# A change to a kernel

A Trainium2 kernel in raw Bass. Each change is traced through the code before it is run; then its result is given, and at the end why.

## The inputs

From the reference program:

~~~python
D_MODEL = 2048
BATCH = 1
SEQ = 128
DEPTH = 1
DEC_BATCH = 1
DEC_SEQ = 256
PAST_LEN = 128
GRID_W = 64
EPS = 1e-6
F32 = jnp.float32
SSD_HEADS = 16
SSD_HEADDIM = 64
SSD_INNER = SSD_HEADS * SSD_HEADDIM
SSD_GROUPS = 4
D_STATE = 64
CONV_W = 5
CHUNK = 128
XBC_DIM = SSD_INNER + 2 * SSD_GROUPS * D_STATE
N_HEADS = 16
KV_HEADS = 4
HEAD_DIM = 64
ATTN_INNER = N_HEADS * HEAD_DIM
KV_INNER = KV_HEADS * HEAD_DIM
Q_BLOCK = 128
ROPE_THETA = 10000.0
POOL_GROUPS = 4
POOL_INNER = 1024
POOL_GROUP_DIM = POOL_INNER // POOL_GROUPS
POOL_WINDOWS = (2, 4, 8, 16)
N_BRANCHES = 3
N_EXPERTS = 16
N_EXPERT_GROUPS = 4
EXPERTS_PER_GROUP = N_EXPERTS // N_EXPERT_GROUPS
TOP_K = 2
D_FF = 512
IN_SPLITS = (SSD_INNER, XBC_DIM, SSD_HEADS, SSD_HEADS, ATTN_INNER, KV_INNER, KV_INNER, POOL_INNER)
D_IN = SSD_INNER + XBC_DIM + 2 * SSD_HEADS + ATTN_INNER + 2 * KV_INNER + POOL_INNER + N_BRANCHES * D_MODEL
kernel_name = 'hybrid_dit_prefix_step'
~~~

The reference program's inputs, by name, type and shape:

~~~text
x_prompt: float32 [1, 128, 2048]
x_sample: float32 [1, 256, 2048]
cache_k: float32 [1, 1, 128, 4, 64]
cache_v: float32 [1, 1, 128, 4, 64]
state_ssd_fwd: float32 [1, 1, 16, 64, 64]
state_ssd_bwd: float32 [1, 1, 16, 64, 64]
c: float32 [1, 2048]
c_ctx: float32 [2048]
w_ada: float32 [1, 2048, 12288]
b_ada: float32 [1, 12288]
norm_mix: float32 [1, 2048]
norm_ffn: float32 [1, 2048]
w_in: float32 [1, 2048, 11296]
conv_w: float32 [1, 5, 1536]
conv_b: float32 [1, 1536]
a_log: float32 [1, 2, 16]
dt_bias: float32 [1, 2, 16]
d_skip: float32 [1, 16]
ssd_norm: float32 [1, 1024]
q_norm: float32 [1, 64]
k_norm: float32 [1, 64]
pool_w: float32 [1, 4, 256, 256]
pool_scale: float32 [1, 1024]
w_ssd_out: float32 [1, 1024, 2048]
w_attn_out: float32 [1, 1024, 2048]
w_pool_out: float32 [1, 1024, 2048]
w_out: float32 [1, 2048, 2048]
w_router: float32 [2048, 16]
b_router: float32 [16]
w_gate_ff: float32 [1, 16, 2048, 512]
w_up_ff: float32 [1, 16, 2048, 512]
w_down_ff: float32 [1, 16, 512, 2048]
norm_final: float32 [2048]
~~~

## The kernel

This version passes the check below. Parts that the changes do not touch are left out, as marked.

~~~python
import contextlib
import concourse.bass as bass
from concourse import mybir
from concourse.bass import ds
import numpy as np
F32 = mybir.dt.float32
F32R = mybir.dt.float32r
I32 = mybir.dt.int32
ACT = mybir.ActivationFunctionType
ALU = mybir.AluOpType
AX = mybir.AxisListType.X
P = 128
D = 2048
KB = D // P
T_CTX, T_LAT, T_PAST = 128, 256, 128
# ... lines 16 to 25 left out
TILE = 1024
R = 6
W = 3
LEAD = 2
ADA_BODY = KB // 2
ADA_FIRST, ADA_CHUNKS = 2 * D // 512, 6 * D // 512
ADA_START = [0, 4, 1, 5, 2, 6, 3, 7]
MIX_AT = [27, 28, 30, 31, 36, 38, 40, 42, 52, 53, 55, 57]
SSD_BLOCKS, ATT_BLOCKS, POOL_BLOCKS = 20, 12, 8
MERGE_TILES = 3 * KB
# ... lines 36 to 38 left out
        self.eng, self.sem, self.n = eng, sem, 0
# ... lines 40 to 44 left out
    def chain(self, ins):
        self.did(ins)
        self.wait()
# ... lines 48 to 50 left out
    for _ in range(3):
        st.chain(nc.vector.tensor_tensor(t, y, y, ALU.mult))
        st.chain(nc.vector.scalar_tensor_tensor(out=t, in0=t, scalar=-0.5, in1=v, op0=ALU.mult, op1=ALU.mult))
        st.chain(nc.vector.scalar_tensor_tensor(out=y, in0=t, scalar=1.5, in1=y, op0=ALU.add, op1=ALU.mult))
class Net:
    def __init__(self, nc, io):
        self.nc, self.io = nc, io
# ... lines 58 to 60 left out
        self.ident = sb("ident", [P, P], F32)
        self.ones = sb("ones", [P, P], F32)
        self.mods = sb("mods", [P, 96, 2], F32)
# ... lines 64 to 69 left out
        self.hhi = sb("hhi", [P, KB, T], F32R)
        self.hlo = sb("hlo", [P, KB, T], F32R)
        self.merged_at = self.at
        self.merged = sb("merged", [P, KB, T], F32)
        self.raw = sb("raw", [P, R, TILE], F32)
        self.whi = sb("whi", [P, W, TILE], F32R)
        self.wlo = sb("wlo", [P, W, TILE], F32R)
        self.arena = self.at
        self.bank = [nc.alloc_psum_tensor(f"bank{i}", [P, 512], F32) for i in range(8)]
        self.landed = [nc.alloc_semaphore(f"tile_landed{i}") for i in range(R)]
        self.hi_done = nc.alloc_semaphore("tile_hi_done")
# ... lines 81 to 91 stand in the diff
        assert self.at <= self.top, (name, self.at - self.top)
        return t
    def keep_top(self, name, shape, dt):
        self.top -= (int(np.prod(shape[1:])) * 4 + 31) // 32 * 32
        return self.nc.alloc_sbuf_tensor_at(name, shape, dt, offset=self.top)
    def steps(self, dve):
        self.dve_steps.eng = dve
        return self.dve_steps
    def sem(self, name):
# ... lines 101 to 140 stand in the diff
    for c in pattern:
        kind = "ada" if c == "a" else "own"
        order.append((kind, n[kind]))
# ... lines 144 to 184 stand in the diff
            if t % 2 == 0:
                pe.wait_ge(N.evac, i * 2 + (N.blk0 + t // 2 + 1))
            N.pe_tile(pe, i, 4, t, N.bank[t // 2][:, 0:T], N.hhi, N.hlo, 8 * (t % 2), KB)
# ... lines 188 to 197 left out
    for _ in range(slots):
        yield
class Scan(Side):
    STEPS = 30
    def __init__(self, N):
        self.N = N
        S, keep, sem = N.S, N.keep, N.sem
# ... lines 205 to 208 left out
        after, N.at = N.at, S["xs_at"]
        S["hi"] = self.ohi = keep("ssd_out_hi", [P, 8, T], F32R)
        S["lo"] = self.olo = keep("ssd_out_lo", [P, 8, T], F32R)
        N.at = max(N.at, after)
# ... lines 213 to 224 left out
        N.at = csb_at
        self.dv, self.du, self.ds, self.dq, self.dp, self.dr, self.dsp = [
            keep("dt_" + n, [32, T], F32) for n in ("v", "u", "s", "q", "p", "r", "sp")]
        N.at = S["ptl_at"] = csb_at
        S["v"] = keep("v_heads", [P, 2, T], F32)
        N.at = N.merged_at
# ... lines 231 to 252 left out
    def rows(self, g):
        return slice(64 * (g % 2), 64 * (g % 2) + 64)
    def sp(self, sp):
        io = self.N.io
# ... lines 257 to 283 left out
    def pe(self, pe):
        N, B, nc = self.N, self.N.bank, self.N.nc
# ... lines 286 to 311 left out
        def turn(n):
# ... lines 313 to 321 left out
            if d == 0:
                rows, gg = self.rows(g), g // 2
# ... lines 324 to 368 left out
        N, B, A = self.N, self.N.bank, self.N.nc.scalar.activation
# ... lines 370 to 421 left out
        for _ in range(3):
# ... lines 423 to 428 left out
    def dve(self, dve, st):
        N, B, V = self.N, self.N.bank, self.N.nc.vector
# ... lines 431 to 449 left out
        st.chain(V.scalar_tensor_tensor(out=dp[:, :], in0=dp[:, :], scalar=1.0, in1=ds_[:, :], op0=ALU.add, op1=ALU.mult))
        dve.wait_ge(self.s_v, 1)
        st.chain(V.tensor_scalar(dv[:, :], dv[:, :], 0.0, None, ALU.max))
        V.scalar_tensor_tensor(out=dsp[:, :], in0=dp[:, :], scalar=2.0, in1=dv[:, :], op0=ALU.mult, op1=ALU.add)\
# ... lines 454 to 457 left out
        V.scalar_tensor_tensor(out=cstok[:, :, :], in0=dttok[:, :, :], scalar=-1.0,
                               in1=self.aexp[:, :].unsqueeze(1).to_broadcast([P, NCH, 32]), op0=ALU.mult, op1=ALU.mult)\
# ... lines 460 to 470 left out
        for n, (g, d) in enumerate(self.steps):
            ec, xd, xdd, s1 = self.parts(n)
            rows, gg = self.rows(g), g // 2
            hs = slice(16 * d + 4 * g, 16 * d + 4 * g + 4)
            row = csb[:, n % 2]
# ... lines 476 to 522 left out
        for _ in range(3):
# ... lines 524 to 534 left out
        for b in range(8):
            dve.wait_ge(self.s_ohi, b + 1)
            V.scalar_tensor_tensor(out=self.olo[:, b, :], in0=z[:, b, :], scalar=0.5, in1=self.ohi[:, b, :].bitcast(F32),
                                   op0=ALU.mult, op1=ALU.subtract).then_inc(self.s_olo, 1)
            if b == 3:
                yield
# ... lines 541 to 550 stand in the diff
    S["z"] = N.keep("ssd_z", [P, 8, T], F32)
    S["xs_at"], N.at = N.at, N.arena
# ... lines 553 to 558 left out
    N.at = S["xs_at"] - 4 * (PADW - 4) * 4
    acc = N.keep("conv_sums", [P, 2, PADW - 4], F32)
    th = N.keep("conv_tanh", [P, 2, PADW - 4], F32)
    N.at = S["q_at"]
    wdh = N.keep("w_dt_hi", [P, KB, P], F32R)
    wdl = N.keep("w_dt_lo", [P, KB, P], F32R)
    N.at = S["btok_at"]
# ... lines 566 to 570 left out
    csilu = N.keep("cond_silu", [P, KB, 2], F32)
    assert N.at <= S["btok_at"] + 6144
# ... lines 573 to 587 stand in the diff
    B = N.bank
    with nc.Block() as block:
        @block.sync
        def _(sp):
            sp.dma_start(cond[:, :, :], io.cond).then_inc(loaded, 16)
            for n in range(4):
                N.load(sp, n)
            sp.dma_start(N.ident[:, :], io.ident).then_inc(consts_in, 16)
            sp.dma_start(N.gains[:, :, :], io.gains).then_inc(consts_in, 16)
            sp.dma_start(bada[:, :], io.b_ada).then_inc(consts_in, 16)
            for n in range(4, R):
                N.load(sp, n)
            for n in range(R, tiles + R):
                if n in (10, 13, 16, 19):
                    b = (n - 10) // 3
                    sp.dma_start(xt[:, 4 * b:4 * b + 4, :], io.x[:, 4 * b:4 * b + 4, :]).then_inc(x_in, 16)
                if n == tiles:
                    sp.dma_start(wdt[:, :, :], io.w_dt).then_inc(s_ld, 16)
                    sp.dma_start(cw[:, :, :], io.conv).then_inc(s_ld, 16)
                N.load(sp, n)
            beside = scan.sp(sp)
            for n in range(tiles + R, tiles + 2 * blocks + R):
                N.load(sp, n)
                next(beside, None)
            for _ in beside:
                pass
# ... lines 614 to 620 stand in the diff
            nc.gpsimd.memset(pad[:, :, :], 0.0).then_inc(s_pads, 1)
# ... lines 622 to 644 stand in the diff
                    A(N.hhi[:, k, a:b], tmp[:, k % 4, a:b], ACT.Identity, bias=N.mods[:, k, g:g + 1], scale=1.0)\
# ... lines 646 to 656 stand in the diff
                    for h in range(2):
                        if b or h:
                            act.wait_ge(s_sqsum, max(2 * b + h - 1, 0))
                        A(sq[:, 2 * h:2 * h + 2, :], xt[:, 4 * b + 2 * h:4 * b + 2 * h + 2, :], ACT.Square).then_inc(s_sq, 1)
# ... lines 661 to 674 stand in the diff
                    A(pad[:, b % 2, 2:2 + T_CTX], out[:, 0:T_CTX], ACT.Copy)
                    A(pad[:, b % 2, 6 + T_CTX:6 + T], out[:, T_CTX:T], ACT.Copy).then_inc(N.evac, 1)
                elif b < zb + 8:
# ... lines 678 to 681 left out
                    A(z[:, j, :], out, ACT.Copy).then_inc(N.evac, 1)
# ... lines 683 to 704 left out
        def _(dve):
            V = nc.vector
            V.sem_inc(N.out_read, 1)
            V.sem_inc(s_conv, 2)
            V.sem_inc(s_fin, 4)
            st = N.steps(dve)
# ... lines 711 to 728 stand in the diff
                    st.chain(V.scalar_tensor_tensor(
                        out=N.mod_a[:, k, :], in0=m, scalar=1.0,
                        in1=N.gains[:, 0, k].unsqueeze(2).to_broadcast([P, 4, 2]), op0=ALU.add, op1=ALU.mult))
            def mix(k):
                if k >= 4:
                    dve.wait_ge(s_mlo, 2 * k - 6)
                for g, (a, b) in enumerate(SEG):
                    V.scalar_tensor_tensor(out=tmp[:, k % 4, a:b], in0=xt[:, k, a:b], scalar=N.mod_a[:, k, g:g + 1],
                                           in1=N.rstd[:, a:b], op0=ALU.mult, op1=ALU.mult).then_inc(s_t, 1)
            def mix_low(k):
                dve.wait_ge(s_mhi, 2 * k + 2)
                for g, (a, b) in enumerate(SEG):
                    V.scalar_tensor_tensor(out=N.hlo[:, k, a:b], in0=tmp[:, k % 4, a:b], scalar=N.mods[:, k, g:g + 1],
# ... lines 742 to 751 stand in the diff
                    st.chain(V.tensor_scalar(N.rs_v[:, :], B[7][:, 0:T], 1.0 / D, EPS, ALU.mult, ALU.add))
                    rsqrt_steps(dve, nc, st, N.rs_v[:, :], N.rstd[:, :], N.rs_t[:, :])
                if s in MIX_AT:
                    mix(MIX_AT.index(s))
# ... lines 756 to 765 stand in the diff
                if s == 1:
                    dve.wait_ge(s_dhi, 1)
                    V.tensor_tensor(wdl[:, :, 0:32], wdt[:, :, :], wdh[:, :, 0:32].bitcast(F32), ALU.subtract).then_inc(s_dlo, 1)
# ... lines 769 to 795 left out
                next(beside, None)
            for _ in beside:
                pass
# ... lines 799 to 825 stand in the diff
                        pe.wait_ge(s_sq, 2 * b + h + 1)
                        for k in range(2):
# ... lines 828 to 834 stand in the diff
                    pe.wait_ge(N.evac, s // 2 + 1)
                if s < 2:
                    pe.wait_ge(s_mlo, KB * (s + 1))
                if s == 2:
                    pe.wait_ge(s_row, chunks)
                N.pe_tile(pe, 0, 0, tiles + s, B[s // 2 % 2][:, 0:T], N.hhi, N.hlo, 8 * (s % 2), KB)
                if s == 6:
                    pe.wait_ge(s_dlo, 1)
                    for k in range(KB):
                        nc.tensor.matmul(B[7][:, 0:T], wdh[:, k, :], N.hhi[:, k, :], start=(k == 0), stop=False)
                        nc.tensor.matmul(B[7][:, 0:T], wdh[:, k, :], N.hlo[:, k, :], start=False, stop=False)
                        last = nc.tensor.matmul(B[7][:, 0:T], wdl[:, k, :], N.hhi[:, k, :], start=False, stop=(k == KB - 1))
                    last.then_inc(s_dt, 1)
                next(beside, None)
# ... lines 849 to 855 stand in the diff
    nc, body = N.nc, len(MERGE_ORDER)
    gt = N.keep("gate_tanh_" + name, [P, T], F32)
    mt = None if first else N.keep("merge_tmp_" + name, [P, T], F32)
    iters = MERGE_TILES // 12
    slots = [(i, t, kind, o) for i in range(iters) for t, (kind, o) in enumerate(MERGE_ORDER)]
    side = side or Side()
    gate_bank, out_bank = N.bank[0][:, 0:T], N.bank[1][:, 0:T]
    with nc.Block() as block:
        @block.sync
        def _(sp):
            beside = side.sp(sp)
# ... lines 867 to 869 left out
            for _ in beside:
                pass
        @block.scalar
# ... lines 873 to 892 stand in the diff
            beside = side.dve(dve, st)
            def merge(i, t, o):
                m = i * 4 + o // 3
                dve.wait_ge(N.gate_read, N.m0 + m + 2)
                dve.wait_ge(N.used, N.tiles_done(i, body, t))
                acc = N.merged[:, m, :]
                nc.vector.scalar_tensor_tensor(out=acc if first else mt[:, :], in0=gt[:, :], scalar=1.0, in1=out_bank,
                                               op0=ALU.add, op1=ALU.mult).then_inc(N.out_read, 1)
                if not first:
                    dve.wait_ge(N.out_read, N.m0 + m + 2)
# ... lines 903 to 917 stand in the diff
        def _(pe):
            beside = side.pe(pe)
# ... lines 920 to 940 stand in the diff
def block_in_phase(N, out, blocks):
    nc, iters = N.nc, blocks // 2
# ... lines 943 to 966 left out
class Attention(Side):
    def __init__(self, N):
        self.N = N
        S, keep, sem = N.S, N.keep, N.sem
        self.q, self.kf, self.v = S["q"], S["kf"], S["v"]
        N.at = S["ptl_at"]
        self.ptl = keep("probs_t_lat", [P, 2, 3, T_LAT], F32)
        end, N.at = N.at, S["ptl_at"] + 2 * T * 4
        self.sq = keep("head_squares", [P, 2, T], F32)
        N.at = max(N.at, end)
# ... lines 977 to 981 left out
        end, N.at = N.at, at
        self.pr = keep("probs", [P, 4, T], F32)
        N.at = max(N.at, end)
# ... lines 985 to 990 left out
        N.at = S["gate_at"]
# ... lines 992 to 998 left out
    def sp(self, sp):
        io = self.N.io
# ... lines 1001 to 1004 left out
        for _ in range(26):
# ... lines 1006 to 1010 left out
        for _ in range(20):
# ... lines 1012 to 1015 left out
        N, B, mm, units = self.N, self.N.bank, self.N.nc.tensor.matmul, self.units
# ... lines 1017 to 1077 left out
        N, B, A, units = self.N, self.N.bank, self.N.nc.scalar.activation, self.units
# ... lines 1079 to 1088 left out
        for _ in range(12):
# ... lines 1090 to 1114 left out
        N, B, V, units = self.N, self.N.bank, self.N.nc.vector, self.units
        U = len(units)
        for _ in range(11):
# ... lines 1118 to 1163 left out
class HeadsSplit(Side):
    def __init__(self, N):
        self.N = N
        N.at = N.arena
        self.s_hi, self.s_lo = N.sem("heads_hi"), N.sem("heads_lo")
    def act(self, act):
        S = self.N.S
# ... lines 1171 to 1173 left out
    def dve(self, dve, st):
        S = self.N.S
# ... lines 1176 to 1183 left out
def pool_phase(N):
    nc, io = N.nc, N.io
    N.at = N.arena
    S = N.S = {}
# ... lines 1188 to 1190 left out
    W = 8 + T_CTX + 8 + T_LAT + 8
# ... lines 1192 to 1199 left out
    sem = N.sem
    s_ld, s_pad, s_dif, s_mm, s_f, s_hi, s_lo, s_zero = [
        sem("po_" + n) for n in ("loads", "pad", "diff", "mm", "scaled", "hi", "lo", "zero")]
# ... lines 1203 to 1270 left out
    N.at = outputs_end
def split_merged_phase(N):
    nc = N.nc
    s_hi, s_lo, x_in = N.sem("merged_hi"), N.sem("merged_lo"), N.sem("x_again")
# ... lines 1275 to 1313 left out
class Experts:
    def __init__(self, N):
        sb, sem = N.keep, N.sem
        N.at, kept_top, N.top = N.arena, N.top, N.nc.sbuf_usable_end // 32 * 32
        N.gate_w = sb("half_gate_weights", [P, NCH, NE], F32)
        N.slot = sb("slot_in_group", [P, NCH, NG], F32)
        N.most = sb("most_in_group", [P, 1], I32)
        N.iota = sb("slot_numbers", [P, P], F32)
# ... lines 1322 to 1327 left out
        self.place = sb("place", [P, NG + 1, T], F32R)
        after, N.at = N.at, pick_at
        self.turn = sb("ident_and_w_router", [P, KB, P + NE], F32)
        assert N.at <= place_at
        N.at = place_at
# ... lines 1333 to 1337 left out
        self.xhi, self.xlo = [None, None], [None, None]
# ... lines 1339 to 1346 left out
        after, N.at = N.at, at
        self.y = sb("y_normed", [P, KB, T], F32)
        self.sq = sb("y_squares", [P, 4, T], F32)
        N.at = at
# ... lines 1351 to 1354 left out
        self.rows = sb("shift_turned", [32, P], F32)
        self.br = sb("b_router_sb", [P, NE], F32)
        self.before = sb("index_before", [P, 4, 4], F32)
# ... lines 1358 to 1368 left out
        N.at, N.top = after, kept_top
# ... lines 1370 to 1375 left out
def out_phase(N, E):
    nc, io, xt, B, sem = N.nc, N.io, N.merged, N.bank, N.sem
    body, iters = len(OUT_ORDER), KB // 4
    tiles = N.tile0 + iters * body
    ada_end = OUT_ORDER.index(("ada", ADA_BODY - 1))
    own_end = [OUT_ORDER.index(("own", 2 * b + 1)) for b in range(4)]
    s_x, s_sq, s_u, s_acc, s_sum, s_mod = [sem("out_" + n) for n in ("x", "squares", "scaled", "acc", "sums", "mod_a")]
    s_ld, s_bt, s_rows, s_st, s_shift, s_zero, s_turn = [
# ... lines 1384 to 1395 left out
    with nc.Block() as block:
# ... lines 1397 to 1419 left out
        def _(act):
            A = nc.scalar.activation
            def of_block(m):
                act.wait_ge(s_x, 4 + 2 * (m + 1))
                if m >= 2:
                    act.wait_ge(s_acc, max(1, m - 2))
                A(E.xsq[:, m % 2, :], xt[:, m, :], ACT.Square).then_inc(s_sq, 1)
# ... lines 1427 to 1436 stand in the diff
                        act.wait_ge(s_mod, 1)
                    if i == 0 and t == 3:
                        A(E.turn[:, :, 0:P], N.ident[:, :].unsqueeze(1).to_broadcast([P, KB, P]), ACT.Copy).then_inc(s_turn, 1)
                    if i == 1 and t == 9:
                        act.wait_ge(s_cs, 1)
                        act.wait_ge(s_zero, 1)
                        A(E.shift[:, :, 0, P:P + NE], two(B[5][:, 0:2 * NE]), ACT.Copy).then_inc(s_cl, 1)
                    if t - 1 in own_end:
# ... lines 1445 to 1455 stand in the diff
                A(E.lgp[:, c * NE:(c + 1) * NE, 2 * q:2 * q + 2].rearrange("p e a -> p a e"), E.h[:, n % 4, :, P:P + NE], ACT.Copy)\
                    .then_inc(s_lg, 1)
# ... lines 1458 to 1460 left out
        def _(dve):
# ... lines 1462 to 1467 left out
            def of_block(m):
                dve.wait_ge(s_sq, m + 1)
                if m >= 2:
                    dve.wait_ge(s_acc, m - 1)
                if m >= 1:
                    V.tensor_tensor(E.acc[:, :], E.xsq[:, 0, :] if m == 1 else E.acc[:, :], E.xsq[:, m % 2, :], ALU.add)\
# ... lines 1474 to 1480 stand in the diff
                        for g, (lo, hi) in enumerate(SEG):
                            V.scalar_tensor_tensor(out=xt[:, m, lo:hi], in0=B[m % 2][:, lo:hi], scalar=N.mods[:, 2 * KB + m, g:g + 1],
                                                   in1=xt[:, m, lo:hi], op0=ALU.mult, op1=ALU.add).then_inc(s_x, 1)
# ... lines 1484 to 1487 left out
                    if i == 1 and t == 3:
                        dve.wait_ge(s_ld, 80)
                        for g in range(2):
                            V.tensor_tensor(E.lgp[:, g * NE:(g + 1) * NE, :].rearrange("p e k -> p k e"), E.turn[:, :, P:P + NE],
                                            shift[:, :, g:g + 1].to_broadcast([P, KB, NE]), ALU.mult).then_inc(s_cp, 1)
# ... lines 1493 to 1500 stand in the diff
            rsqrt_steps(dve, nc, st, E.rv[:, :], E.ry[:, :], E.rt[:, :])
            dve.wait_ge(s_shift, 32)
# ... lines 1503 to 1519 left out
            before, bi, sc, ex, wt, rk, sel, gs, gr, gb = E.before, E.bi, E.sc, E.ex, E.wt, E.rk, E.sel, E.gs, E.gr, E.gb
# ... lines 1521 to 1550 left out
        def _(pe):
            mm = nc.tensor.matmul
            for i in range(iters):
                for t, (kind, o) in enumerate(OUT_ORDER):
                    if kind == "ada":
                        ada_product(N, pe, i, body, t, o)
                    else:
# ... lines 1558 to 1564 stand in the diff
                    if i == 1 and t == 5:
                        pe.wait_ge(s_cp, 3)
# ... lines 1567 to 1569 left out
            for n, (q, c) in enumerate(units):
                bank = B[ring[q % 2][c]]
                pe.wait_ge(s_u, 2 * (2 * q + 2))
                if q >= 2:
# ... lines 1574 to 1580 stand in the diff
                              start=True, stop=True)
                last.then_inc(s_mm, 1)
# ... lines 1583 to 1599 left out
    N.top = nc.sbuf_usable_end // 32 * 32
# ... lines 1601 to 1605 left out
def expert_round(N, E, r):
    nc, B, body = N.nc, N.bank, NG // 2 * len(FF_ORDER)
    A, V = nc.scalar.activation, nc.vector
# ... lines 1609 to 1614 left out
    with nc.Block() as block:
# ... lines 1616 to 1768 left out
        def _(pe):
            with in_round(N, pe, r):
# ... lines 1771 to 1778 left out
                def scatter(i, half, m, banks=(6,)):
# ... lines 1780 to 1783 left out
                    o, f = B[banks[m % len(banks)]][:, 0:T], slice(m * P, (m + 1) * P)
                    rhs = E.place[:, ds(i * 2 + half, 1), :].rearrange("p a t -> p (a t)")
# ... lines 1786 to 1793 stand in the diff
                        nc.tensor.matmul(out, xl, N.whi[:, s, w], start=False, stop=False)
                        ins = nc.tensor.matmul(out, xh, N.wlo[:, s, w], start=False, stop=(last and kk == 1))
                    ins.then_inc(N.used, 1)
# ... lines 1797 to 1868 left out
    N = Net(nc, io)
# ... lines 1870 to 1874 left out
    N.at = N.arena
# ... lines 1876 to 1890 left out
def lay_out(a):
# ... lines 1892 to 1899 left out
    ada = flat(blocks_b(a["w_ada"][0]))
    def beside(order, own, chunk):
        n = sum(kind == "own" for kind, _ in order)
        own = own.reshape(-1, n, P, TILE)
# ... lines 1904 to 1907 left out
        return beside(MERGE_ORDER, np.concatenate([g, o], axis=1), ADA_FIRST + 4 * i)
# ... lines 1909 to 1920 left out
    row, lane = np.arange(P)[:, None], np.arange(P)[None, :]
# ... lines 1922 to 1942 left out
        before=np.broadcast_to(np.tri(4, k=-1, dtype=f), (P, 4, 4)),
# ... lines 1944 to 1954 left out
        b_ada=by_block(a["b_ada"][0], 96), gains=gains, ident=np.eye(P, dtype=f),
# ... lines 1956 to 1977 left out
    y, k, v, st = [np.asarray(res["out_" + n]) for n, _shape in OUTPUTS]
    y = y.transpose(2, 1, 0).reshape(1, T, D)
    k = k.transpose(2, 1, 0).reshape(1, 1, T_CTX, KV, HD)
    st = st.reshape(2, HD, 2, 2, 4, HD).transpose(3, 2, 0, 4, 5, 1).reshape(2, 1, 1, SSD_H, HD, HD)
    return (np.ascontiguousarray(y[:, :T_CTX]), np.ascontiguousarray(y[:, T_CTX:]), np.ascontiguousarray(k),
            v.reshape(1, 1, T_CTX, KV, HD), np.ascontiguousarray(st[0]), np.ascontiguousarray(st[1]))
~~~

## The check

Each version is built for the chip and then run in the instruction-level simulator with its race detector on. The run must end, and the outputs must be finite and agree with the reference within bounds. A version can fail by a data race, a semaphore race, a deadlock, NaN or inf, wrong values, a read of memory that it has not written, or a refusal by the build. The simulator fills memory that was never written with NaN and refuses most reads of bytes that still belong to an earlier tile.

## Change 1, to the kernel above

~~~diff
--- before.py
+++ after.py
@@ -81,11 +81,20 @@
         self.lo_done = nc.alloc_semaphore("tile_lo_done")
         self.dve_steps = Steps(None, nc.alloc_semaphore("dve_steps"))
         self.used = nc.alloc_semaphore("tile_used")
+        self.ada_used = nc.alloc_semaphore("cond_tile_used")
         self.tile0 = 0
         ada_ssd, merge, qkv = ADA_FIRST * ADA_BODY + 2 * SSD_BLOCKS, len(MERGE_ORDER) * 4, 2 * ATT_BLOCKS
         self.order = [ADA_BODY * c + t for c in ADA_START for t in range(ADA_BODY)] + list(range(ADA_FIRST * ADA_BODY, ada_ssd)) + list(range(ada_ssd + merge, ada_ssd + merge + qkv)) \
             + list(range(ada_ssd, ada_ssd + merge)) + list(range(ada_ssd + merge + qkv, io.dense.shape[0] - R))
         self.dense_tiles, self.moe_tiles = io.dense.shape[0] - R, io.moe.shape[0] - R
+        merge_kinds = [kind for kind, _ in MERGE_ORDER] * 4
+        kinds = ["ada"] * (ADA_FIRST * ADA_BODY) + ["own"] * (2 * (SSD_BLOCKS + ATT_BLOCKS)) + merge_kinds + merge_kinds \
+            + ["own"] * (2 * POOL_BLOCKS) + merge_kinds + [kind for kind, _ in OUT_ORDER] * 4
+        assert len(kinds) == self.dense_tiles
+        self.own_tiles = [n for n, kind in enumerate(kinds) if kind == "own"]
+        self.cond_tiles = [n for n, kind in enumerate(kinds) if kind == "ada"]
+        self.own_no = {n: k for k, n in enumerate(self.own_tiles)}
+        self.cond_no = {n: k for k, n in enumerate(self.cond_tiles)}
     def keep(self, name, shape, dt):
         t = self.nc.alloc_sbuf_tensor_at(name, shape, dt, offset=self.at)
         self.at += (int(np.prod(shape[1:])) * 4 + 31) // 32 * 32
@@ -101,40 +110,51 @@
         return self.nc.alloc_semaphore(name)
     def tile(self, i, body, t):
         return i * body + self.tile0 + t
+    def own(self, n):
+        return self.own_no[n] if n < self.dense_tiles else n - len(self.cond_tiles)
+    def place(self, k):
+        return self.own_tiles[k] if k < len(self.own_tiles) else k + len(self.cond_tiles)
     def load(self, sp, n):
-        if n >= R:
-            sp.wait_ge(self.lo_done, n - R + 1)
+        if n - R in self.cond_no:
+            sp.wait_ge(self.ada_used, self.cond_no[n - R] + 1)
+        elif n >= R:
+            sp.wait_ge(self.lo_done, self.own(n - R) + 1)
         src = self.io.dense[self.order[n]] if n < self.dense_tiles else self.io.moe[(n - self.dense_tiles) % self.moe_tiles]
         sp.dma_start(self.raw[:, n % R, :], src).then_inc(self.landed[n % R], 16)
-    def sp_start(self, sp):
-        for n in range(R):
-            self.load(sp, n)
     def sp_tiles(self, sp, iters, body):
         for n in range(self.tile0, self.tile0 + iters * body):
             self.load(sp, n + R)
+    def wait_landed(self, eng, n):
+        eng.wait_ge(self.landed[n % R], 16 * (n // R + 1))
+    def split_high(self, act, k):
+        n = self.place(k)
+        self.wait_landed(act, n)
+        if k >= W:
+            act.wait_ge(self.used, k - W + 1)
+        self.nc.scalar.activation(self.whi[:, k % W, :], self.raw[:, n % R, :], ACT.Copy).then_inc(self.hi_done, 1)
+    def split_low(self, dve, k):
+        n = self.place(k)
+        dve.wait_ge(self.hi_done, k + 1)
+        self.nc.vector.tensor_tensor(self.wlo[:, k % W, :], self.raw[:, n % R, :], self.whi[:, k % W, :].bitcast(F32),
+                                     ALU.subtract).then_inc(self.lo_done, 1)
     def act_hi(self, act, i, body, t):
-        n = self.tile(i, body, t) + LEAD
-        act.wait_ge(self.landed[n % R], 16 * (n // R + 1))
-        if n >= W:
-            act.wait_ge(self.used, n - W + 1)
-        self.nc.scalar.activation(self.whi[:, n % W, :], self.raw[:, n % R, :], ACT.Copy).then_inc(self.hi_done, 1)
+        self.split_high(act, self.own(self.tile(i, body, t)) + LEAD)
     def dve_lo(self, dve, i, body, t):
-        n = self.tile(i, body, t) + LEAD
-        dve.wait_ge(self.hi_done, n + 1)
-        self.nc.vector.tensor_tensor(self.wlo[:, n % W, :], self.raw[:, n % R, :], self.whi[:, n % W, :].bitcast(F32),
-                                     ALU.subtract).then_inc(self.lo_done, 1)
-    def pe_tile(self, pe, i, body, t, out, xhi, xlo, k0, blocks):
-        n = self.tile(i, body, t)
+        self.split_low(dve, self.own(self.tile(i, body, t)) + LEAD)
+    def pe_tile(self, pe, i, body, t, out, xhi, xlo, k0, blocks, between=None):
+        n = self.own(self.tile(i, body, t))
         s = n % W
         pe.wait_ge(self.lo_done, n + 1)
         for kk in range(8):
             k, c = k0 + kk, slice(kk * P, kk * P + P)
+            if kk == 4 and between is not None:
+                next(between, None)
             self.nc.tensor.matmul(out, self.whi[:, s, c], xhi[:, k, :], start=(k == 0), stop=False)
             self.nc.tensor.matmul(out, self.whi[:, s, c], xlo[:, k, :], start=False, stop=False)
             last = self.nc.tensor.matmul(out, self.wlo[:, s, c], xhi[:, k, :], start=False, stop=(k == blocks - 1))
         last.then_inc(self.used, 1)
     def tiles_done(self, i, body, t):
-        return self.tile(i, body, t) + 1
+        return self.own(self.tile(i, body, t)) + 1
 def among(own, pattern):
     n = {"own": 0, "ada": 0}
     order = []
@@ -144,41 +164,43 @@
         n[kind] += 1
     assert n == {"own": own, "ada": ADA_BODY}
     return order
-MERGE_ORDER = among(12, "oaoao" * 4)
-OUT_ORDER = among(8, "oo" "aaa" "oo" "aaa" "oo" "aa" "oo")
+MERGE_ORDER = among(12, "oooaaaaooo" * 2)
+OUT_ORDER = among(8, "oo" "aaaa" "oo" "oo" "aaaa" "oo")
+SIDE_STEPS = (2, 2, 1)
+MERGE_ADA_END = MERGE_ORDER.index(("ada", ADA_BODY - 1))
+def cond_blocks(N, n, a, bank):
+    for kk in range(2):
+        k, c = 2 * a + kk, slice(kk * 512, kk * 512 + 512)
+        j = slice(32 * (k % 4), 32 * (k % 4) + 32)
+        last = N.nc.tensor.matmul(bank[j, :], N.cst[:, k, :], N.raw[:, n % R, c], start=(k < 4), stop=(k >= KB - 4))
+    last.then_inc(N.ada_used, 1)
+def cond_fold(N, pe, p):
+    s_row, s_fold, s_add = N.ada_sems
+    pe.wait_ge(s_row, p + 1)
+    if p:
+        pe.wait_ge(s_add, p)
+    for q in range(4):
+        last = N.nc.tensor.matmul(N.bank[6][:, 2 * q:2 * q + 2], N.ada_rows[:, q * P:q * P + P], N.cond_sum[:, :], start=True,
+                                  stop=True)
+    last.then_inc(s_fold, 1)
+def cond_bias(N, dve, p, ch):
+    _s_row, s_fold, s_add = N.ada_sems
+    dve.wait_ge(s_fold, p + 1)
+    N.nc.vector.tensor_tensor(N.mods[:, 4 * ch:4 * ch + 4, :], N.bank[6][:, 0:8].rearrange("p (q g) -> p q g", g=2),
+                              N.b_ada[:, 4 * ch:4 * ch + 4].unsqueeze(2).to_broadcast([P, 4, 2]), ALU.add).then_inc(s_add, 1)
 def ada_product(N, pe, i, body, t, a):
-    nc = N.nc
-    pe.wait_ge(N.lo_done, N.tile(i, body, t) + 1)
+    n = N.tile(i, body, t)
+    N.wait_landed(pe, n)
     if a == 0:
         pe.wait_ge(N.ada_sems[0], i + N.ada0)
-    for kk in range(2):
-        k, c = 2 * a + kk, slice(kk * 512, kk * 512 + 512)
-        nc.tensor.matmul(N.bank[7][:, :], N.cst[:, k, :], N.whi[:, N.tile(i, body, t) % W, c], start=(k == 0), stop=False)
-        last = nc.tensor.matmul(N.bank[7][:, :], N.cst[:, k, :], N.wlo[:, N.tile(i, body, t) % W, c], start=False, stop=(k == KB - 1))
-    last.then_inc(N.used, 1)
-def ada_row(N, act, i, body, t):
-    act.wait_ge(N.used, N.tiles_done(i, body, t))
+    cond_blocks(N, n, a, N.bank[7])
+def ada_row(N, act, i):
+    act.wait_ge(N.ada_used, (i + N.ada0 + 1) * ADA_BODY)
     N.nc.scalar.activation(N.ada_rows[:, :], N.bank[7][:, :], ACT.Copy).then_inc(N.ada_sems[0], 1)
-def ada_transposes(N, pe, i):
-    s_row, s_tr, s_four, _s_add = N.ada_sems
-    pe.wait_ge(s_row, i + (N.ada0 + 1))
-    pe.wait_ge(s_four, i + (N.ada0 + 1))
-    for q in range(4):
-        last = N.nc.tensor.transpose(N.bank[6][:, q * P:q * P + P], N.ada_rows[:, q * P:q * P + P], N.ident[:, :])
-    last.then_inc(s_tr, 1)
-def ada_turned(N, act, i):
-    _s_row, s_tr, s_four, s_add = N.ada_sems
-    act.wait_ge(s_tr, i + (N.ada0 + 1))
-    act.wait_ge(s_add, i + N.ada0)
-    N.nc.scalar.activation(N.ada_four[:, :, :], N.bank[6][:, :].rearrange("p (a b) -> p a b", a=4)[:, :, 0:4], ACT.Copy)\
-        .then_inc(s_four, 1)
-def ada_add(N, dve, st, i):
-    _s_row, _s_tr, s_four, s_add = N.ada_sems
-    m = N.mods[:, ds(i * 4 + 4 * N.ada0, 4), :]
-    dve.wait_ge(s_four, i + (N.ada0 + 2))
-    st.chain(N.nc.vector.tensor_tensor(m, N.ada_four[:, :, 0:2], N.ada_four[:, :, 2:4], ALU.add))
-    N.nc.vector.tensor_tensor(m, m, N.b_ada[:, ds(i * 4 + 4 * N.ada0, 4)].unsqueeze(2).to_broadcast([P, 4, 2]), ALU.add)\
-        .then_inc(s_add, 1)
+def ada_fold(N, pe, i):
+    cond_fold(N, pe, i + N.ada0)
+def ada_add(N, dve, i):
+    cond_bias(N, dve, i + N.ada0, i + N.ada0)
 def pe_blocks(N, pe, iters):
     for i in range(0, iters):
         for t in range(4):
@@ -541,10 +563,10 @@
 def mix_phase(N):
     nc, io, body, chunks, tiles = N.nc, N.io, ADA_BODY, ADA_FIRST, ADA_FIRST * ADA_BODY
     sem = N.sem
-    cst = N.cst = N.keep_top("cond_parts", [P, KB, P], F32R)
+    cst = N.cst = N.keep_top("cond_padded", [P, KB, 32], F32)
     bada = N.b_ada = N.keep_top("b_ada_sb", [P, 96], F32)
     rows = N.ada_rows = N.keep_top("ada_rows", [P, 512], F32)
-    four = N.ada_four = N.keep_top("ada_four", [P, 4, 4], F32)
+    N.cond_sum = N.keep_top("cond_sum", [P, 2], F32)
     xt = N.xt = N.merged
     N.at = N.arena
     S = N.S = {}
@@ -573,15 +595,14 @@
     z, q, kf, v = S["z"], S["q"], S["kf"], S["v"]
     zb, blocks = 12, 32
     s_zt, scan.s_z = sem("z_tanh"), sem("z_gate")
-    loaded, s_tanh, s_silu, s_chi, s_clo, s_zero = [sem("ada_" + n) for n in ("loaded", "tanh", "silu", "chi", "clo", "zero")]
+    loaded, s_tanh, s_padded, s_zero, s_sumsel = [sem("ada_" + n) for n in ("loaded", "tanh", "padded", "zero", "sum_columns")]
     consts_in, x_in = sem("consts_in"), sem("x_in")
-    s_sq, s_sqsum, s_row, s_tr, s_four, s_add = [
-        sem("ada_" + n) for n in ("squares", "sqsum", "row", "tr", "four", "add")]
+    s_sq, s_sqsum, s_row, s_fold, s_add = [sem("ada_" + n) for n in ("squares", "sqsum", "row", "fold", "add")]
     s_t, s_mhi, s_mlo = [sem("mix" + n) for n in ("_t", "_hi", "_lo")]
     s_ld, s_pads, s_dhi, s_dlo, s_dt = [sem("sin_" + n) for n in ("loads", "zero", "dthi", "dtlo", "dt")]
     scan.s_mixed, scan.s_dt = s_mlo, s_dt
     s_conv, s_fin, s_xtanh = [sem("sin_" + n) for n in ("conv", "xs", "tanh")]
-    N.ada_sems, N.ada0 = (s_row, s_tr, s_four, s_add), chunks
+    N.ada_sems, N.ada0 = (s_row, s_fold, s_add), chunks
     scan.s_fin = s_fin
     N.evac, N.blk0 = sem("block_evacuated"), blocks
     N.gate_read, N.out_read, N.m0 = sem("gate_bank_read"), sem("out_bank_read"), 0
@@ -614,7 +635,7 @@
             sp.wait_ge(s_ld, 32)
         @block.gpsimd
         def _(pool):
-            nc.gpsimd.memset(cst[:, :, :].bitcast(F32), 0.0).then_inc(s_zero, 1)
+            nc.gpsimd.memset(cst[:, :, :], 0.0).then_inc(s_zero, 1)
             nc.gpsimd.memset(N.ones[:, :], 1.0).then_inc(s_zero, 1)
             nc.gpsimd.memset(wdh[:, :, :].bitcast(F32), 0.0).then_inc(s_pads, 1)
             nc.gpsimd.memset(wdl[:, :, :].bitcast(F32), 0.0).then_inc(s_pads, 1)
@@ -622,23 +643,13 @@
         @block.scalar
         def _(act):
             A = nc.scalar.activation
-            nc.scalar.sem_inc(s_four, 1)
             nc.scalar.sem_inc(N.evac, 2)
             nc.scalar.sem_inc(N.gate_read, 1)
             act.wait_ge(loaded, 16)
             A(ctanh[:, :, :], cond[:, :, :], ACT.Tanh, scale=0.5).then_inc(s_tanh, 1)
-            for t in range(-LEAD, 0):
-                N.act_hi(act, 0, 0, t)
-            act.wait_ge(s_silu, 1)
-            act.wait_ge(s_zero, 1)
-            A(cst[:, :, 0:2], csilu[:, :, :], ACT.Copy).then_inc(s_chi, 1)
             def row_copy(p):
-                act.wait_ge(N.used, body * (p + 1))
+                act.wait_ge(N.ada_used, body * (p + 1))
                 A(rows[:, :], B[p % 2][:, :], ACT.Copy).then_inc(s_row, 1)
-            def turned(p):
-                act.wait_ge(s_tr, p + 1)
-                act.wait_ge(s_add, p)
-                A(four[:, :, :], B[6][:, :].rearrange("p (a b) -> p a b", a=4)[:, :, 0:4], ACT.Copy).then_inc(s_four, 1)
             def mix_high(k):
                 act.wait_ge(s_t, 2 * k + 2)
                 for g, (a, b) in enumerate(SEG):
@@ -646,11 +657,8 @@
                         .then_inc(s_mhi, 1)
             for s in range(tiles):
                 p, t = s // body, s % body
-                N.act_hi(act, 0, 0, s)
                 if t == 0 and p:
                     row_copy(p - 1)
-                if t == 2 and p:
-                    turned(p - 1)
                 if 13 <= s < 25 and s % 3 == 1:
                     b = s // 3 - 4
                     act.wait_ge(x_in, 16 * (b + 1))
@@ -661,14 +669,15 @@
                 if s - 1 in MIX_AT:
                     mix_high(MIX_AT.index(s - 1))
             row_copy(chunks - 1)
-            turned(chunks - 1)
+            for k in range(LEAD):
+                N.split_high(act, k)
             for k in range(12, KB):
                 mix_high(k)
             act.wait_ge(s_ld, 32)
             act.wait_ge(s_pads, 3)
             beside = scan.act(act)
             def evacuate(b):
-                act.wait_ge(N.used, tiles + 2 * b + 2)
+                act.wait_ge(N.used, 2 * b + 2)
                 out = B[b % 2][:, 0:T]
                 if b < zb:
                     act.wait_ge(s_conv, b + 1)
@@ -711,18 +720,14 @@
             dve.wait_ge(s_tanh, 1)
             st.chain(V.scalar_tensor_tensor(out=csilu[:, :, :], in0=ctanh[:, :, :], scalar=1.0, in1=cond[:, :, :],
                                             op0=ALU.add, op1=ALU.mult))
-            V.tensor_scalar(csilu[:, :, :], csilu[:, :, :], 0.5, None, ALU.mult).then_inc(s_silu, 1)
-            for t in range(-LEAD, 0):
-                N.dve_lo(dve, 0, 0, t)
-            dve.wait_ge(s_silu, 1)
-            dve.wait_ge(s_chi, 1)
-            V.tensor_tensor(cst[:, :, 2:4], csilu[:, :, :], cst[:, :, 0:2].bitcast(F32), ALU.subtract).then_inc(s_clo, 1)
+            dve.wait_ge(s_zero, 1)
+            V.tensor_scalar(cst[:, :, 0:2], csilu[:, :, :], 0.5, None, ALU.mult).then_inc(s_padded, 1)
+            dve.wait_ge(consts_in, 48)
+            V.reduce_sum(N.cond_sum[:, :], N.ident[:, :].rearrange("p (j c) -> p c j", j=4)[:, 0:2, :], AX).then_inc(s_sumsel, 1)
             def add(p):
                 ch = ADA_START[p]
                 m = N.mods[:, 4 * ch:4 * ch + 4, :]
-                dve.wait_ge(s_four, p + 2)
-                st.chain(V.tensor_tensor(m, four[:, :, 0:2], four[:, :, 2:4], ALU.add))
-                V.tensor_tensor(m, m, bada[:, 4 * ch:4 * ch + 4].unsqueeze(2).to_broadcast([P, 4, 2]), ALU.add).then_inc(s_add, 1)
+                cond_bias(N, dve, p, ch)
                 if p % 2 == 1:
                     k = slice(4 * (p // 2), 4 * (p // 2) + 4)
                     dve.wait_ge(s_add, p + 1)
@@ -742,10 +747,7 @@
                                            in1=N.hhi[:, k, a:b].bitcast(F32), op0=ALU.add, op1=ALU.subtract).then_inc(s_mlo, 1)
             for s in range(tiles):
                 p, t = s // body, s % body
-                N.dve_lo(dve, 0, 0, s)
                 if t == 3 and p:
-                    if p == 1:
-                        dve.wait_ge(consts_in, 48)
                     add(p - 1)
                 if s == 25:
                     dve.wait_ge(s_sqsum, 8)
@@ -756,10 +758,12 @@
                 if s - 2 in MIX_AT:
                     mix_low(MIX_AT.index(s - 2))
             add(chunks - 1)
+            N.split_low(dve, 0)
             for k in range(12, KB):
                 mix(k)
             for k in range(12, KB):
                 mix_low(k)
+            N.split_low(dve, 1)
             beside = scan.dve(dve, st)
             for s in range(2 * blocks):
                 N.dve_lo(dve, 0, 0, tiles + s)
@@ -799,27 +803,17 @@
         @block.tensor
         def _(pe):
             pe.wait_ge(s_zero, 2)
-            pe.wait_ge(s_clo, 1)
-            def transposes(p):
-                if p == 0:
-                    pe.wait_ge(consts_in, 48)
-                pe.wait_ge(s_row, p + 1)
-                pe.wait_ge(s_four, p + 1)
-                for q in range(4):
-                    last = nc.tensor.transpose(B[6][:, q * P:q * P + P], rows[:, q * P:q * P + P], N.ident[:, :])
-                last.then_inc(s_tr, 1)
+            pe.wait_ge(s_padded, 1)
             for s in range(tiles):
                 p, t = s // body, s % body
-                pe.wait_ge(N.lo_done, s + 1)
+                N.wait_landed(pe, s)
                 if t == 0 and p >= 2:
                     pe.wait_ge(s_row, p - 1)
-                for kk in range(2):
-                    k, c = 2 * t + kk, slice(kk * 512, kk * 512 + 512)
-                    nc.tensor.matmul(B[p % 2][:, :], cst[:, k, :], N.whi[:, s % W, c], start=(k == 0), stop=False)
-                    last = nc.tensor.matmul(B[p % 2][:, :], cst[:, k, :], N.wlo[:, s % W, c], start=False, stop=(k == KB - 1))
-                last.then_inc(N.used, 1)
+                cond_blocks(N, s, t, B[p % 2])
                 if t == 1 and p:
-                    transposes(p - 1)
+                    if p == 1:
+                        pe.wait_ge(s_sumsel, 1)
+                    cond_fold(N, pe, p - 1)
                 if 14 <= s < 26 and s % 3 == 2:
                     b = s // 3 - 4
                     for h in range(2):
@@ -828,7 +822,7 @@
                             last = nc.tensor.matmul(B[7][:, 0:T], N.ones[:, :], sq[:, 2 * h + k, :],
                                                     start=(b + h + k == 0), stop=(4 * b + 2 * h + k == KB - 1))
                         last.then_inc(s_sqsum, 1)
-            transposes(chunks - 1)
+            cond_fold(N, pe, chunks - 1)
             beside = scan.pe(pe)
             for s in range(2 * blocks):
                 if s % 2 == 0:
@@ -849,7 +843,7 @@
             for _ in beside:
                 pass
     N.tile0 += tiles + 2 * blocks
-    nc.clear_and_free_semaphores([loaded, s_tanh, s_silu, s_chi, s_clo, s_zero, consts_in, x_in, s_sq, s_sqsum, s_t, s_mhi, s_mlo,
+    nc.clear_and_free_semaphores([loaded, s_tanh, s_padded, s_zero, s_sumsel, consts_in, x_in, s_sq, s_sqsum, s_t, s_mhi, s_mlo,
                                   s_ld, s_pads, s_dhi, s_dlo, s_dt, s_conv, s_fin, s_xtanh, s_zt])
     nc.all_engine_barrier()
 def merge_phase(N, ohi, olo, first, name, side=None):
@@ -873,20 +867,20 @@
         def _(act):
             beside = side.act(act)
             for i, t, kind, o in slots:
+                if kind == "ada":
+                    continue
                 N.act_hi(act, i, body, t)
-                if kind == "own" and o % 3 == 2:
+                if o % 3 == 2:
                     m = i * 4 + o // 3
                     act.wait_ge(N.out_read, N.m0 + m + 1)
-                    act.wait_ge(N.used, N.tiles_done(i, body, t - 1))
+                    act.wait_ge(N.used, N.own(N.tile(i, body, t)))
                     nc.scalar.activation(gt[:, :], gate_bank, ACT.Tanh, scale=0.5).then_inc(N.gate_read, 1)
-                if t == body - 1:
-                    ada_row(N, act, i, body, body - 2)
-                if t == 1 and i > 0:
-                    ada_turned(N, act, i - 1)
-                next(beside, None)
+                if t == MERGE_ADA_END + 1:
+                    ada_row(N, act, i)
+                for _ in range(SIDE_STEPS[o % 3]):
+                    next(beside, None)
             for _ in beside:
                 pass
-            ada_turned(N, act, iters - 1)
         @block.vector
         def _(dve):
             st = N.steps(dve)
@@ -903,15 +897,18 @@
                     st.chain(nc.vector.tensor_tensor(acc, acc, mt[:, :], ALU.add))
             before = None
             for i, t, kind, o in slots:
+                if kind == "ada":
+                    continue
                 N.dve_lo(dve, i, body, t)
                 if before:
                     merge(*before)
-                before = (i, t, o) if kind == "own" and o % 3 == 2 else None
-                if t == 2 and i > 0:
-                    ada_add(N, dve, st, i - 1)
-                next(beside, None)
+                before = (i, t, o) if o % 3 == 2 else None
+                if o == 2 and i > 0:
+                    ada_add(N, dve, i - 1)
+                for _ in range(SIDE_STEPS[o % 3]):
+                    next(beside, None)
             merge(*before)
-            ada_add(N, dve, st, iters - 1)
+            ada_add(N, dve, iters - 1)
             for _ in beside:
                 pass
         @block.tensor
@@ -920,21 +917,22 @@
             for i, t, kind, o in slots:
                 if kind == "ada":
                     ada_product(N, pe, i, body, t, o)
+                    continue
+                m = i * 4 + o // 3
+                between = beside if SIDE_STEPS[o % 3] == 2 else None
+                if o % 3 == 0:
+                    pe.wait_ge(N.gate_read, N.m0 + m + 1)
+                if o % 3 == 2:
+                    pe.wait_ge(N.out_read, N.m0 + m + 1)
+                    N.pe_tile(pe, i, body, t, out_bank, ohi, olo, 0, 8, between)
                 else:
-                    m = i * 4 + o // 3
-                    if o % 3 == 0:
-                        pe.wait_ge(N.gate_read, N.m0 + m + 1)
-                    if o % 3 == 2:
-                        pe.wait_ge(N.out_read, N.m0 + m + 1)
-                        N.pe_tile(pe, i, body, t, out_bank, ohi, olo, 0, 8)
-                    else:
-                        N.pe_tile(pe, i, body, t, gate_bank, N.hhi, N.hlo, 8 * (o % 3), KB)
-                if t == 0 and i > 0:
-                    ada_transposes(N, pe, i - 1)
+                    N.pe_tile(pe, i, body, t, gate_bank, N.hhi, N.hlo, 8 * (o % 3), KB, between)
+                if o == 0 and i > 0:
+                    ada_fold(N, pe, i - 1)
                 next(beside, None)
             for _ in beside:
                 pass
-            ada_transposes(N, pe, iters - 1)
+            ada_fold(N, pe, iters - 1)
     N.tile0 += iters * body
     N.ada0 += iters
     N.m0 += KB
@@ -1427,10 +1425,11 @@
                 for g, (lo, hi) in enumerate(SEG):
                     A(E.u[:, m, lo:hi], xt[:, m, lo:hi], ACT.Copy, scale=N.mod_a[:, m, g:g + 1]).then_inc(s_u, 1)
             for i in range(iters):
-                for t in range(body):
-                    N.act_hi(act, i, body, t)
+                for t, (kind, _o) in enumerate(OUT_ORDER):
+                    if kind == "own":
+                        N.act_hi(act, i, body, t)
                     if t == ada_end + 1:
-                        ada_row(N, act, i, body, ada_end)
+                        ada_row(N, act, i)
                     if i == 0 and t == 1:
                         act.wait_ge(s_bt, 1)
                         A(E.rows[:, :], B[5][0:32, 0:P], ACT.Copy).then_inc(s_rows, 1)
@@ -1445,11 +1444,8 @@
                         of_block(4 * i + own_end.index(t - 1))
                     if t == 0 and i:
                         of_block(4 * i - 1)
-                    if t == 1 and i:
-                        ada_turned(N, act, i - 1)
-            ada_turned(N, act, iters - 1)
             of_block(KB - 1)
-            act.wait_ge(N.used, tiles)
+            act.wait_ge(N.used, N.own(tiles))
             for n, (q, c) in enumerate(units):
                 act.wait_ge(s_h, n + 1)
                 A(N.hhi[:, 2 * q:2 * q + 2, c * P:(c + 1) * P], E.h[:, n % 4, :, 0:P], ACT.Copy).then_inc(s_hh, 1)
@@ -1474,7 +1470,8 @@
                         .then_inc(s_acc, 1)
             for i in range(iters):
                 for t, (kind, o) in enumerate(OUT_ORDER):
-                    N.dve_lo(dve, i, body, t)
+                    if kind == "own":
+                        N.dve_lo(dve, i, body, t)
                     if kind == "own" and o % 2 == 1:
                         m = 4 * i + o // 2
                         dve.wait_ge(N.used, N.tiles_done(i, body, t))
@@ -1493,8 +1490,8 @@
                         dve.wait_ge(s_cp, 2)
                         V.reduce_sum(E.const[:, :], E.lgp[:, 0:2 * NE, :], AX).then_inc(s_cp, 1)
                     if t == 3 and i:
-                        ada_add(N, dve, st, i - 1)
-            ada_add(N, dve, st, iters - 1)
+                        ada_add(N, dve, i - 1)
+            ada_add(N, dve, iters - 1)
             of_block(KB - 1)
             dve.wait_ge(s_sum, 1)
             st.chain(V.tensor_scalar(E.rv[:, :], B[1][:, 0:NCH], 1.0 / D, EPS, ALU.mult, ALU.add))
@@ -1558,7 +1555,7 @@
                         if o % 2 == 0:
                             pe.wait_ge(s_x, i * 8 + (o + 2))
                         if t == body - 1:
-                            ada_transposes(N, pe, i)
+                            ada_fold(N, pe, i)
                         N.pe_tile(pe, i, body, t, B[o // 2 % 2][:, 0:T], N.hhi, N.hlo, 8 * (o % 2), KB)
                     if i == 0 and t == 0:
                         nc.tensor.transpose(B[5][0:32, 0:P], shift.rearrange("p k g -> p (k g)"), N.ident[:, :]).then_inc(s_bt, 1)
@@ -1574,7 +1571,7 @@
                     pe.wait_ge(s_h, n - 5)
                 elif q == 1:
                     pe.wait_ge(s_cl, 1)
-                    pe.wait_ge(N.ada_sems[2], N.ada0 + iters + 1)
+                    pe.wait_ge(N.ada_sems[2], N.ada0 + iters)
                     pe.wait_ge(s_x, 2 * KB + 4)
                 for b in range(2):
                     last = mm(bank[:, b * (P + NE):(b + 1) * (P + NE)], E.u[:, 2 * q + b, c * P:(c + 1) * P], E.turn[:, 2 * q + b, :],
@@ -1786,8 +1783,9 @@
                     nc.tensor.matmul(o, E.yhi[:, f], rhs, start=True, stop=False)
                     nc.tensor.matmul(o, E.ylo[:, f], rhs, start=False, stop=True).then_inc(E.s_sc, 1)
                 def product(i, t, out, parts, k0, first, last):
-                    s = N.tile(i, body, t) % W
-                    pe.wait_ge(N.lo_done, N.tile(i, body, t) + 1)
+                    n = N.own(N.tile(i, body, t))
+                    s = n % W
+                    pe.wait_ge(N.lo_done, n + 1)
                     for kk in range(2):
                         (xh, xl), w = parts(k0 + kk), slice(kk * 512, kk * 512 + 512)
                         nc.tensor.matmul(out, xh, N.whi[:, s, w], start=(first and kk == 0), stop=False)
~~~

### Trace

1. Hunks in order.
- `Net.__init__`: new semaphore `ada_used`, a static list `kinds`, and maps `own_no`, `cond_no`.
- `load`, `split_high`, `split_low`, `pe_tile`, `tiles_done`: `whi`/`wlo` slots and `lo_done`, `hi_done`, `used` now count own tiles only. Condition tiles are read from `raw` directly.
- `MERGE_ORDER`, `OUT_ORDER`: new patterns; `SIDE_STEPS`; `cond_blocks`, `cond_fold`, `cond_bias`.
- `mix_phase`: `cst` becomes [P, 16, 32] F32, `cond_sum` replaces `four`; ACT, DVE and PE loops are rewritten.
- `merge_phase`, `out_phase`: condition work uses `ada_fold`/`ada_add`; side steps are regrouped.
- `expert_round`: `product` uses the own count.

2. Counts. `MERGE_ORDER` has 12 own and 8 ada, 20 as before. `OUT_ORDER` is 2+4+2+2+4+2 = 16 with 8 own and 8 ada. `kinds` is 64+64+80+80+24+80+64 = 456. Condition tiles number 64+16*8 = 192, own tiles 264. `place(264)` gives 456, the first expert tile, and `own(456)` gives 264. The order of `kinds` follows `self.order`: ada, SSD and qkv blocks, merge, then the rest. The counts agree.

3. Does the algebra of `cond_blocks` hold? For k = 0..3 the outputs are partitions 0-31, 32-63, 64-95, 96-127 of one bank, each with `start=(k < 4)`; k = 4..15 accumulate by k % 4. Four groups are open in one bank. The Trainium skill's PSUM page says a first matmul clears bits of the bank only on the quadrants it writes, and that groups in different quadrants are independent. The four outputs fill all 128 partitions, so `A(rows[:, :], B[p % 2][:, :], ...)` reads only written PSUM. Columns 2..31 of `cst` are zero from the memset, so the other rows are zero, not NaN.

4. Are the operands legal? Stationary `cst` is F32 [128, 32], moving `raw` is F32 [128, 512], output fp32 of exactly one bank. Output start 96 is the doubtful one; the skill's TensorE page allows column starts 0/32/64/96. These tiles differ by column and share all rows, which is not the forbidden row-tile case. In `cond_bias` only `bank[6]` is in PSUM. Legal by those rules.

5. `cond_sum`: ident viewed as `p (j c) -> p c j`, j=4, c=32, slice 0:2, reduced over j, gives 1 where p % 32 == c. The fold `ada_rows[:, q].T @ cond_sum` therefore sums the four quadrant rows for each condition column and lands transposed at `2 * q : 2 * q + 2`. Four `start=True` matmuls share bank 6, but each is complete alone and columns differ, so cleared bits do no harm. `cond_bias` reads exactly columns 0:8.

6. First writers. DVE waits `s_zero` 1 before writing `cst[:, :, 0:2]`; the pool's first memset is `cst`. PE waits `s_zero` 2 and `s_padded` 1. `csilu` is written through `st.chain`. `ident` is read after `consts_in` 48, the full sum of three DMAs, and PE waits `s_sumsel` at p == 1 before the first fold. `b_ada` and `gains` are covered by the same 48 in DVE order.

7. Is `raw` overwritten early? `load(6)` waits `ada_used` 1, which tile 0's last matmul raises; `load(63)` waits 58; `load(70)` waits `lo_done` own(64)+1 = 1. DVE's low split follows `hi_done`, so ACT has read too. Each `landed` slot has no second DMA in flight before its consumer finishes, so 16*(n//6+1) cannot be met by mixed increments.

8. `rows` has one buffer. Can `row_copy(p)` overwrite it before `cond_fold(p - 1)` read it? Fold p-1 is issued at t == 1 of chunk p; `row_copy(p)` waits `ada_used` 8(p+1), raised at t == 7. The skill says matmuls start and complete in program order, so the fold is done. In merge the fold of i-1 precedes iteration i's products; in out it comes at t == 15 of the same iteration. Bank 6 is kept by `s_add >= p`.

9. Banks 0 and 1 in mix: chunk p waits `s_row` p-1 before reusing bank p % 2. The last `cond_fold(7)` waits `s_row` 8 before any block product, so both banks have been read.

10. The start of the own stream: ACT calls `split_high` for 0 and 1; DVE calls `split_low(0)` and `split_low(1)`; then `dve_lo(dve, 0, 0, tiles + s)` gives s+2. `evacuate(b)` waits `used` 2b+2, which matches own counting from zero. ACT's matching loop call is left out. Early waits in mix: DVE `add(p-1)` at 8p+3 needs fold p-1 at PE 8p+1, which needs `s_row` from ACT 8p and `s_add` p-1 from 8(p-1)+3. No cycle.

11. `w_dt` is sent at n == 64, now behind `ada_used` 58 rather than `lo_done`. Could it run ahead of old DVE work? PE's fold at s = 49 waits `s_add` 5, which DVE raises at s = 43, after the s = 25 RMS work. The exact overlay of `wdt` is left out; what the printed lines show is ordered.

12. Merge deadlock? Own positions are 0,1,2,7,8,9,10,11,12,17,18,19. The widest lead: at t = 2 ACT splits own 4 at position 8; `load(8)` needs tile 2's low split, done at t = 0. At t = 7 own 5 (position 9) needs ada tile 3 consumed; PE reaches it after own 2 and needs only `landed` and the old `s_row`. At t = 17 own 11 (position 19) needs tile 13, also done by PE alone. `ada_row` there (t = 16+1, an own slot, so not skipped) waits 8 products, all before PE's t = 17. DVE's `merge` after own 2 comes before PE's own 5 waits `out_read`. Closed.

13. Side steps: old count 20 per iteration on each engine; new is (2+2+1)*4 = 20 on ACT and DVE, and on PE one inside the tile plus one after for o % 3 in 0, 1. Totals stay 80, so DVE's `ada_add` standing before its leftover steps meets the same leftover as before. Can the mid-tile step wait on ACT's same-index step stuck behind that tile? ACT at slot k waits `used >= k`, counting tiles before k; DVE likewise. So same-index steps are reachable. The bodies of the generators are largely left out. Mid-tile matmuls fall within the gate accumulation, which already stayed open across a side step between its two tiles.

14. `gt` and the gate: `N.used >= own(tile)` at o % 3 == 2 means both gate tiles are done; `out_read` m+1 protects `gt`.

15. Out: `ada_end` is 13, `ada_row` at t = 14 waits products ended at 13; the fold at t = 15 waits that row and `s_add` of i-1 from DVE t = 3. ACT at t = 8 splits own 6 at position 14, needing tile 8 split, done at t = 6. `s_cp` and the other fixed slots stay in loops over every t. The wait for q == 1 on `ada_sems[2]` is now `s_add` at 20+4 = 24, the full number of adds, so bank 6 is free.

16. Space: `cst` shrinks from 8192 to 2048 bytes, `ada_four` 64 to `cond_sum` 32. No growth.

17. Nothing printed fails. The riskiest new access is the four column groups into one bank with start partition 96, closed by the quadrant-wise clear and the allowed column starts. The remaining doubt is in left-out users of tile counts and side-step pacing. The forecast is a pass.

Verdict before the run: it passes the check (chance of passing: 80 in 100).

### Result

The version failed with a semaphore race.

~~~text
SemaphoreRace: Activation (I-434) waits for semaphore $158 x_in >= 16, which can be met by SP (I-135) (incremented it to 16) and also by SP (I-149) (incremented it to 48): on hardware the wait may pass after either.
~~~

## Trying a fix

Activation's wait `x_in >= 16` can be met by I-135 (to 16) or I-149 (to 48). Counting SP instructions puts the first `xt` DMA, at n == 10, at I-135 and the third, at n == 16, at I-149. `load(15)` before the third waits only `ada_used` 10; tile 9 was loaded before the first `xt` DMA, so nothing proves that one complete. At s == 13 the old `act_hi` had waited for tile 15, issued behind two `xt` DMAs, which likely covered this wait. The change removed it: ACT waits only `ada_used` 8 first. Increments of different DMAs can therefore fill one count. The repair can identify the block. A semaphore per block does so without slowing SP behind ACT; the waits for 32, 48 and 64 sit in the same line.

~~~diff
--- before.py
+++ after.py
@@ -597,5 +597,5 @@
     s_zt, scan.s_z = sem("z_tanh"), sem("z_gate")
     loaded, s_tanh, s_padded, s_zero, s_sumsel = [sem("ada_" + n) for n in ("loaded", "tanh", "padded", "zero", "sum_columns")]
-    consts_in, x_in = sem("consts_in"), sem("x_in")
+    consts_in, x_in = sem("consts_in"), [sem(f"x_in{b}") for b in range(4)]
     s_sq, s_sqsum, s_row, s_fold, s_add = [sem("ada_" + n) for n in ("squares", "sqsum", "row", "fold", "add")]
     s_t, s_mhi, s_mlo = [sem("mix" + n) for n in ("_t", "_hi", "_lo")]
@@ -622,5 +622,5 @@
                 if n in (10, 13, 16, 19):
                     b = (n - 10) // 3
-                    sp.dma_start(xt[:, 4 * b:4 * b + 4, :], io.x[:, 4 * b:4 * b + 4, :]).then_inc(x_in, 16)
+                    sp.dma_start(xt[:, 4 * b:4 * b + 4, :], io.x[:, 4 * b:4 * b + 4, :]).then_inc(x_in[b], 16)
                 if n == tiles:
                     sp.dma_start(wdt[:, :, :], io.w_dt).then_inc(s_ld, 16)
@@ -662,5 +662,5 @@
                 if 13 <= s < 25 and s % 3 == 1:
                     b = s // 3 - 4
-                    act.wait_ge(x_in, 16 * (b + 1))
+                    act.wait_ge(x_in[b], 16)
                     for h in range(2):
                         if b or h:
@@ -844,5 +844,5 @@
                 pass
     N.tile0 += tiles + 2 * blocks
-    nc.clear_and_free_semaphores([loaded, s_tanh, s_padded, s_zero, s_sumsel, consts_in, x_in, s_sq, s_sqsum, s_t, s_mhi, s_mlo,
+    nc.clear_and_free_semaphores([loaded, s_tanh, s_padded, s_zero, s_sumsel, consts_in, *x_in, s_sq, s_sqsum, s_t, s_mhi, s_mlo,
                                   s_ld, s_pads, s_dhi, s_dlo, s_dt, s_conv, s_fin, s_xtanh, s_zt])
     nc.all_engine_barrier()
~~~

Each `x_in[b]` receives one DMA's 16 increments and has one printed wait for 16, so another block cannot satisfy it. DVE reads `xt` only after the squares and sums of all four blocks. The patch takes three more semaphores in this phase and frees them at its end; a left-out use of `x_in` would break the build. The larger risk is a later fault in the regrouped side steps or a left-out tile count, which this early race could have hidden. Chance of passing: 66 in 100.

The patched version passed the check.

The pass confirms that the `x_in` race is gone, though the patched version was not run on a chip. It does not test which part of the old pacing had covered the waits. The patch cures the fault and gives up three semaphores in this phase, but no overlap. The cause's "ACT waits only `ada_used` 8 first" is too narrow: Activation also waits for `loaded` 16, which proves nothing about `xt`.

## Why change 1 failed

Where DMAs share a semaphore, an increment that a wait did not count is safe only when ordered after the wait or after the increments it counted, unless something else proves that the counted DMAs have landed. The Trainium skill's DMA page has the case: DMAs in flight on one semaphore can fill each other's count. Before the change, the `landed` waits in `act_hi` likely protected these lines, through the skill's strongly ordered semaphore write. A chip could square `xt` bytes not yet landed (not run).

The trace in hindsight. No step visited `act.wait_ge(x_in, 16 * (b + 1))`. For DMAs, step 7 tested shared counts only for `landed`, and step 6 only for the full sum 48 of `consts_in`; `x_in`, which is also waited at partial sums, was passed over. Step 11 did look at a DMA whose pacing moved from `lo_done` to `ada_used`, but only at `w_dt`, and asked only about order against old DVE work.

Step 1 reduced the removed `N.act_hi(act, 0, 0, s)` to "loops are rewritten", so the waits that went with it, `landed` for tile s + 2 among them, were never listed. Setting those tiles beside the issue points n = 10, 13, 16 and 19 would have shown what the shared count leaned on.

Step 17 is false where it says "Nothing printed fails", and the riskiest place was not the column groups. Step 2 miscounts: `2 * POOL_BLOCKS` is 16, not 24, so `kinds` has 448 entries, own tiles number 256, and `place(256)` gives 448. Its conclusion that the counts agree still holds with these numbers, and the patched version, with only `x_in` changed, passes.

To carry over. When an edit removes a wait, check every partial-sum wait that follows it, on that engine or on one that it paced, for several DMAs sharing the semaphore. Each increment that such a wait does not count must still be ordered after the wait or after the increments it counts, unless something else proves that the counted DMAs have landed; the removed wait may have been that proof.
